# A change to a kernel

A Trainium2 kernel in Tile for eight cores. Each change is traced through the code before it is run; then its result is given, and at the end why.

## The reference

~~~python
import jax, jax.numpy as jnp
from jax import lax
import numpy as np
D_MODEL = 1024
BATCH = 1
SEQ = 512
DEPTH = 2
CHUNK = 64
N_MIXERS = 2
N_CONV_LAYERS = (DEPTH + 1) // 2
N_SSD_LAYERS = DEPTH // 2
N_MOD = 6
EPS = 1e-6
SC_WIDTH = 3
M_EXPAND = 2
M_D_INNER = M_EXPAND * D_MODEL
M_HEAD_DIM = 64
M_N_HEADS = M_D_INNER // M_HEAD_DIM
M_N_GROUPS = 8
M_HEADS_PER_GROUP = M_N_HEADS // M_N_GROUPS
M_D_STATE = 128
M_CONV_WIDTH = 4
M_CONV_DIM = M_D_INNER + 2 * M_N_GROUPS * M_D_STATE
M_IN_DIM = M_D_INNER + M_CONV_DIM + M_N_HEADS
SSD_CHUNK = CHUNK
D_FF = -(-8 * D_MODEL // (3 * 256)) * 256
kernel_name = "hybrid_shortconv_ssd_streaming_trunk"
def rms_normalize(x):
    xf = x.astype(jnp.float32)
    xf = xf * lax.rsqrt(jnp.mean(xf * xf, axis=-1, keepdims=True) + EPS)
    return xf.astype(x.dtype)
def rmsnorm(x, g):
    return rms_normalize(x) * g
def causal_depthwise_conv(x, w):
    k_width = w.shape[0]
    s = x.shape[1]
    xp = jnp.pad(x, ((0, 0), (k_width - 1, 0), (0, 0)))
    y = w[0] * xp[:, 0:s]
    for k in range(1, k_width):
        y = y + w[k] * xp[:, k:k + s]
    return y
def short_conv_mixer(h, w_in, conv_w, w_out):
    b_gate, c_gate, v = jnp.split(h @ w_in, 3, axis=-1)
    u = causal_depthwise_conv(c_gate * v, conv_w)
    return (b_gate * u) @ w_out
def ssd_chunked(xh, dt, a, bm, cm):
    bsz, s, g, r, p = xh.shape
    n = bm.shape[-1]
    nc, l = s // SSD_CHUNK, SSD_CHUNK
    dtype = xh.dtype
    xdt = (xh * dt[..., None].astype(dtype)).reshape(bsz, nc, l, g, r, p)
    bm = bm.reshape(bsz, nc, l, g, n)
    cm = cm.reshape(bsz, nc, l, g, n)
    cs = jnp.cumsum((dt * a).reshape(bsz, nc, l, g, r), axis=2)
    causal = jnp.tril(jnp.ones((l, l), dtype=bool))[None, None, :, :, None, None]
    seg = cs[:, :, :, None] - cs[:, :, None]
    decay = jnp.exp(jnp.where(causal, seg, -jnp.inf)).astype(dtype)
    cb = jnp.einsum('bclgn,bcsgn->bclsg', cm, bm)
    y_diag = jnp.einsum('bclsgr,bcsgrp->bclgrp', cb[..., None] * decay, xdt)
    decay_to_end = jnp.exp(cs[:, :, -1:] - cs).astype(dtype)
    states = jnp.einsum('bclgn,bclgr,bclgrp->bcgrpn', bm, decay_to_end, xdt)
    chunk_decay = jnp.exp(cs[:, :, -1]).astype(dtype)
    def step(state, inp):
        st, dec = inp
        return state * dec[..., None, None] + st, state
    h0 = jnp.zeros((bsz, g, r, p, n), dtype)
    _, prev = lax.scan(step, h0, (jnp.moveaxis(states, 1, 0), jnp.moveaxis(chunk_decay, 1, 0)))
    prev = jnp.moveaxis(prev, 0, 1)
    y_off = jnp.einsum('bclgn,bcgrpn,bclgr->bclgrp', cm, prev, jnp.exp(cs).astype(dtype))
    return (y_diag + y_off).reshape(bsz, s, g, r, p)
def ssd_mixer(h, w_in, conv_w, conv_b, dt_bias, a_log, d_skip, norm_g, w_out):
    bsz, s, _ = h.shape
    g, r, p, n = M_N_GROUPS, M_HEADS_PER_GROUP, M_HEAD_DIM, M_D_STATE
    z, xbc, dt_raw = jnp.split(h @ w_in, [M_D_INNER, M_D_INNER + M_CONV_DIM], axis=-1)
    xbc = jax.nn.silu(causal_depthwise_conv(xbc, conv_w) + conv_b)
    xs, bm, cm = jnp.split(xbc, [M_D_INNER, M_D_INNER + g * n], axis=-1)
    xs = xs.reshape(bsz, s, g, r, p)
    bm = bm.reshape(bsz, s, g, n)
    cm = cm.reshape(bsz, s, g, n)
    dt = jax.nn.softplus(dt_raw.astype(jnp.float32) + dt_bias.astype(jnp.float32)).reshape(bsz, s, g, r)
    a = -jnp.exp(a_log.astype(jnp.float32)).reshape(g, r)
    y = ssd_chunked(xs, dt, a, bm, cm) + d_skip.reshape(g, r)[:, :, None] * xs
    y = y.reshape(bsz, s, M_D_INNER) * jax.nn.silu(z)
    y = rms_normalize(y.reshape(bsz, s, g, M_D_INNER // g)).reshape(bsz, s, M_D_INNER) * norm_g
    return y @ w_out
def swiglu_ffn(h, w_in, w_out):
    gate, up = jnp.split(h @ w_in, 2, axis=-1)
    return (jax.nn.silu(gate) * up) @ w_out
def setup_float32(seed: int = 0) -> dict:
    key = jax.random.key(0)
    ks = jax.random.split(key, 20)
    f32 = jnp.float32
    nrm = lambda k, shape, scale: jax.random.normal(k, shape, f32) * scale
    dt_init = jnp.exp(jax.random.uniform(ks[11], (N_SSD_LAYERS, M_N_HEADS), f32,
                                         np.log(1e-3), np.log(1e-1)))
    return {
        "x": nrm(ks[0], (BATCH, SEQ, D_MODEL), 1.0),
        "c": nrm(ks[1], (BATCH, D_MODEL), 1.0),
        "ada_w": nrm(ks[2], (D_MODEL, DEPTH * N_MOD * D_MODEL), 0.5 * D_MODEL ** -0.5),
        "ada_b": nrm(ks[3], (DEPTH * N_MOD * D_MODEL,), 0.02),
        "norm_g": 1.0 + nrm(ks[4], (DEPTH, 4, D_MODEL), 0.02),
        "a_w_in": nrm(ks[5], (N_CONV_LAYERS, D_MODEL, 3 * D_MODEL), D_MODEL ** -0.5),
        "a_conv_w": nrm(ks[6], (N_CONV_LAYERS, SC_WIDTH, D_MODEL), SC_WIDTH ** -0.5),
        "a_w_out": nrm(ks[7], (N_CONV_LAYERS, D_MODEL, D_MODEL), D_MODEL ** -0.5),
        "m_w_in": nrm(ks[8], (N_SSD_LAYERS, D_MODEL, M_IN_DIM), D_MODEL ** -0.5),
        "m_conv_w": nrm(ks[9], (N_SSD_LAYERS, M_CONV_WIDTH, M_CONV_DIM), M_CONV_WIDTH ** -0.5),
        "m_conv_b": nrm(ks[10], (N_SSD_LAYERS, M_CONV_DIM), 0.02),
        "m_dt_bias": dt_init + jnp.log(-jnp.expm1(-dt_init)),
        "m_a_log": jnp.log(jax.random.uniform(ks[12], (N_SSD_LAYERS, M_N_HEADS), f32, 1.0, 16.0)),
        "m_d": 1.0 + nrm(ks[13], (N_SSD_LAYERS, M_N_HEADS), 0.1),
        "m_norm_g": 1.0 + nrm(ks[14], (N_SSD_LAYERS, M_D_INNER), 0.02),
        "m_w_out": nrm(ks[15], (N_SSD_LAYERS, M_D_INNER, D_MODEL), M_D_INNER ** -0.5),
        "f_w_in": nrm(ks[16], (DEPTH, D_MODEL, 2 * D_FF), D_MODEL ** -0.5),
        "f_w_out": nrm(ks[17], (DEPTH, D_FF, D_MODEL), D_FF ** -0.5),
    }
def reference_float32(x, c, ada_w, ada_b, norm_g, a_w_in, a_conv_w, a_w_out, m_w_in, m_conv_w,
              m_conv_b, m_dt_bias, m_a_log, m_d, m_norm_g, m_w_out, f_w_in, f_w_out):
    bsz = x.shape[0]
    mod = (jax.nn.silu(c) @ ada_w + ada_b).reshape(bsz, DEPTH, 2, 3, D_MODEL)
    for i in range(DEPTH):
        j = i // N_MIXERS
        shift, scale, gate = (mod[:, i, 0, k][:, None, :] for k in range(3))
        h = rmsnorm(x, norm_g[i, 0]) * (1.0 + scale) + shift
        if i % N_MIXERS == 0:
            y = short_conv_mixer(h, a_w_in[j], a_conv_w[j], a_w_out[j])
        else:
            y = ssd_mixer(h, m_w_in[j], m_conv_w[j], m_conv_b[j], m_dt_bias[j], m_a_log[j],
                          m_d[j], m_norm_g[j], m_w_out[j])
        x = x + gate * rmsnorm(y, norm_g[i, 1])
        shift, scale, gate = (mod[:, i, 1, k][:, None, :] for k in range(3))
        h = rmsnorm(x, norm_g[i, 2]) * (1.0 + scale) + shift
        y = swiglu_ffn(h, f_w_in[i], f_w_out[i])
        x = x + gate * rmsnorm(y, norm_g[i, 3])
    return x
_drawn_inputs = setup_float32
def setup_float32(seed=0):
    import zlib
    import numpy as np
    out = dict(_drawn_inputs(seed))
    spreads = {}
    factors = {'norm_g': 2.715, 'm_conv_b': 8.0, 'm_d': 28.264, 'm_norm_g': 42.831}
    for name, (base, spread) in spreads.items():
        noise = np.random.default_rng([zlib.crc32(name.encode()), seed]).standard_normal(out[name].shape)
        drawn = base * np.exp(spread * noise) if base else spread * noise
        out[name] = __import__('jax').numpy.asarray(drawn.astype(out[name].dtype))
    for name, factor in factors.items():
        out[name] = (out[name] * factor).astype(out[name].dtype)
    return out
def setup_inputs():
    return {k: jnp.asarray(v).astype(jnp.bfloat16) for k, v in setup_float32(0).items()}
def reference(**inputs):
    out = reference_float32(**{k: v.astype(jnp.float32) for k, v in inputs.items()})
    return jax.tree.map(lambda v: v.astype(jnp.bfloat16), out)
~~~

## The kernel

This version passes the check below. Parts that the changes do not touch are left out, as marked.

~~~python
from concourse import mybir, bass
F32 = mybir.dt.float32
BF = mybir.dt.bfloat16
I32 = mybir.dt.int32
ALU = mybir.AluOpType
ACTF = mybir.ActivationFunctionType
AX = mybir.AxisListType
G8 = [list(range(8))]
ET = mybir.EngineType
CORES = ("core_a", "core_b", "hbm")
P = 128
T = 512
NPC = 2
PT = T // NPC
ST = PT // 8
CH = 128
NCH = PT // CH
# ... lines 18 to 36 left out
        self.alts, self.lat, self.banks, self.ready, self.idx, self.rdma = alts, lat, banks, ready, idx, rdma
# ... lines 38 to 40 left out
class Bank:
    def __init__(self):
        self.uses, self.left, self.end, self.id = 0, 0, 0.0, None
class Plan:
    def __init__(self):
        self.ops, self.writer, self.readers, self.base, self.sub = [], {}, {}, "", ""
    def op(self, eng, dur, rd, wr, fn, lat=0.0, banks=(), ready=0.0, rdma=0.0):
        return self.flex({eng: (dur, fn)}, rd, wr, lat, banks, ready, rdma)
# ... lines 49 to 83 left out
    def run(self, start, nbanks, busy, window, lead, idle=None):
        wait = {o: len(o.preds) for o in self.ops}
        ready = {o: max(o.ready, start) for o in self.ops}
# ... lines 87 to 95 left out
        while cand:
# ... lines 97 to 137 left out
            for n in o.succs:
                ready[n] = max(ready[n], done + n.preds[o])
# ... lines 140 to 143 left out
def kernel(tc, ins, outs):
# ... lines 145 to 147 left out
    V, A, PE, PL, SP = nc.vector, nc.scalar, nc.tensor, nc.gpsimd, nc.sync
    with ExitStack() as es:
        es.enter_context(nc.allow_low_precision("bf16 matmul operands"))
        es.enter_context(nc.allow_non_contiguous_dma("small vectors"))
        const = es.enter_context(tc.tile_pool(name="const", bufs=1))
        wp = es.enter_context(tc.tile_pool(name="w", bufs=1))
        big = es.enter_context(tc.tile_pool(name="big", bufs=1))
        wk = es.enter_context(tc.tile_pool(name="wk", bufs=1))
        psum = es.enter_context(tc.tile_pool(name="psum", bufs=1, space=bass.MemoryType.PSUM))
# ... lines 157 to 159 left out
        cvec = const.tile([P, 1], BF, name="cvec")
        v1 = const.tile([96, P], BF, name="v1")
        v2 = const.tile([96, P], BF, name="v2")
        with tc.manual_schedule(engines={ET.Activation}):
            A.dma_start(out=cvec[:], in_=ins["c"][0, :].rearrange("(p o) -> p o", o=1))
            A.preload_act_table_set("natural_log_exp_and_others")
            A.dma_start(out=v1[:], in_=ins["ada_b"][:].rearrange("(j q) -> j q", q=P))
            A.dma_start(out=v2[0:64, :], in_=ins["norm_g"][:, :, :].rearrange("i n (f q) -> (i n f) q", q=P))
            A.dma_start(out=v2[64:67, :], in_=ins["a_conv_w"][0, :, :])
        pid = SP.partition_id()
# ... lines 170 to 172 left out
        def load(out, in_):
            i = SP.dma_start(out=out, in_=in_)
            if len(queue) >= depth[0]:
                tc.add_manual_dep(i.ins, queue[-depth[0]].ins.name,
# ... lines 177 to 179 left out
            if mixing[0]:
                issue_small()
        smalls = []
        def small(out, in_):
            smalls.append((out, in_))
        def issue_small():
            if smalls:
                o, i = smalls.pop(0)
                SP.dma_start(out=o, in_=i)
        for k in range(2):
            small(v2[67 + 4 * k:71 + 4 * k, :],
                         ins["m_conv_w"][0, :, bass.ds(pid * 256 + k * P, P)])
        for k in range(2):
# ... lines 193 to 203 stand in the diff
        small(alog[:], ins["m_a_log"][0:1, :].to_broadcast([P, 4]))
        dsk = const.tile([P, 2], BF, name="dsk")
        dv = ins["m_d"][0, :].rearrange("(b h) -> h b", h=2)
        for h in range(2):
            small(dsk[64 * h:64 * h + 64, :], dv[h:h + 1, :].to_broadcast([64, 2]))
        ada = wp.tile([P, 96, P], BF, name="ada", tag="sh1")
        adav = ins["ada_w"][:, :].rearrange("p (j q) -> p j q", q=P)
        def load_ada(lo, hi):
            for j in range(lo, hi, 8):
                load(ada[:, j:j + 8, :], adav[:, j:j + 8, :])
        xboth = wp.tile([P, 8, 1024], BF, name="xboth", tag="sh0")
        xin = xboth[:, 0:4, :]
        xn = xboth[:, 4:8, :]
        xv = ins["x"][0, :, :].rearrange("(k p) d -> p k d", p=P)
# ... lines 218 to 222 left out
        for b in (1, 2, 0):
            for kh in range(2):
                load(wa[:, 4 * kh:4 * kh + 4, b, :],
                             ins["a_w_in"][0, 512 * kh:512 * kh + 512, bass.ds(pid * P + b * 1024, P)].rearrange("(k p) q -> p k q", p=P))
# ... lines 227 to 232 left out
        load(wao[:], ins["a_w_out"][0, :, :].rearrange("p (f q) -> p f q", q=P))
        depth[0] = 3
        xo = const.tile([ST * NPC, 1024], BF, name="xo")
        for q in range(NPC):
            load(xo[q * ST:(q + 1) * ST, :], ins["x"][0, bass.ds(pid * ST + q * PT, ST), :])
        wfi, wfo = [], []
        def load_ffn(i):
            w = wp.tile([P, 8, 2, FF], BF, name=f"wfi{i}")
            for kh in range(2):
                for b in range(2):
                    load(w[:, 4 * kh:4 * kh + 4, b, :],
                                 ins["f_w_in"][i, 512 * kh:512 * kh + 512, bass.ds(pid * FF + b * 2816, FF)].rearrange("(k p) q -> p k q", p=P))
            wo = wp.tile([P, 3, 1024], BF, name=f"wfo{i}")
            for k in range(2):
                load(wo[:, k, :], ins["f_w_out"][i, k * P:(k + 1) * P, :])
            load(wo[0:96, 2, :], ins["f_w_out"][i, 256:352, :])
# ... lines 249 to 256 left out
        def wmcol(lo, n, off):
            for kh in range(2):
                load(wm[:, 4 * kh:4 * kh + 4, lo:lo + n],
                             ins["m_w_in"][0, 512 * kh:512 * kh + 512, bass.ds(off, n)].rearrange("(k p) q -> p k q", p=P))
        wmcol(0, 256, pid * 256)
        wmcol(256, 4, pid * 4 + 6144)
        wmcol(516, 128, pid * 128 + 4096)
        wmcol(644, 128, pid * 128 + 5120)
        wmcol(260, 256, pid * 256 + 2048)
        depth[0] = 1
        wmo = wp.tile([P, 2, 1024], BF, name="wmo")
        for k in range(2):
            load(wmo[:, k, :], ins["m_w_out"][0, k * P:(k + 1) * P, :])
        load_ffn(1)
        while smalls:
            issue_small()
        ident = const.tile([P, P], BF, name="ident")
        PL.memset(ident[:], 0.0)
        PL.affine_select(out=ident[:], in_=ident[:], compare_op=ALU.not_equal, fill=1.0, base=0,
                         pattern=[[-1, P]], channel_multiplier=1)
        ident8 = const.tile([P, P], BF, name="ident8")
        V.tensor_scalar(out=ident8[:], in0=ident[:], scalar1=0.125, scalar2=None, op0=ALU.mult)
        onesm = const.tile([P, P], BF, name="onesm")
# ... lines 280 to 295 stand in the diff
                                 pattern=[[1, P]], channel_multiplier=-1)
        def rsqrt(dst, ms, tmp):
            A.activation(out=tmp, in_=ms, func=ACTF.Ln, bias=epsc[:])
            A.activation(out=dst, in_=tmp, func=ACTF.Exp, scale=-0.5)
        def sigmoid(t, src):
            A.activation(out=t, in_=src, func=ACTF.Exp, scale=-1.0)
            A.activation(out=t, in_=t, func=ACTF.Ln, bias=1.0)
            A.activation(out=t, in_=t, func=ACTF.Exp, scale=-1.0)
        csg = const.tile([P, 1], F32, name="csg")
        with tc.high_priority():
            sigmoid(csg[:], cvec[:])
        sc = const.tile([P, 1], BF, name="sc")
        PL.tensor_tensor(out=sc[:], in0=csg[:], in1=cvec[:], op=ALU.mult)
        vt = const.tile([P, 192], F32, name="vt")
        modt = const.tile([P, 96], F32, name="modt")
        allps = {}
        def mod_dot(lo, hi, pm):
            PE.matmul(pm[:, 0:hi - lo], lhsT=v1[:], rhs=ident8[0:96, lo:hi], start=True, stop=False)
            for j in range(lo, hi):
                PE.matmul(pm[:, j - lo:j - lo + 1], lhsT=ada[:, j, :], rhs=sc[:], start=False, stop=j == hi - 1)
        def mod_share(lo, hi):
            n = hi - lo
            allps[lo] = const.tile([P, 8, n], F32, name=f"allp{lo}")
# ... lines 319 to 321 left out
        parts = {lo: const.tile([P, hi - lo], F32, name=f"part{lo}") for lo, hi in ((0, 16), (16, 40), (40, 96))}
        def mod_fin(lo, hi):
            at = max(k for k in allps if k <= lo)
            V.tensor_reduce(out=modt[:, lo:hi], in_=allps[at][:, :, lo - at:hi - at].rearrange("p r j -> p j r"), axis=AX.X, op=ALU.add)
        def vec_transpose():
            pv = bank(1, BF)
            PE.transpose(pv[:, 0:67], v2[0:67, :], ident[0:67, 0:67])
            V.tensor_copy(vt[:, 96:163], pv[:, 0:67])
        Sv = const.tile([P, 4, 8], F32, name="Sv")
        Gv = const.tile([P, 4, 8], F32, name="Gv")
# ... lines 332 to 336 left out
        def mod_pre(L):
            V.scalar_tensor_tensor(out=Sv[:, L, :], in0=modj(L, 1), scalar=1.0, in1=ng(L, 0), op0=ALU.add, op1=ALU.mult)
        def mod_post(L):
            V.tensor_tensor(out=Gv[:, L, :], in0=modj(L, 2), in1=ng(L, 1), op=ALU.mult)
        hfull = [big.tile([P, 8, 8, ST], BF, name=f"h{q}") for q in range(NPC)]
        xr = [big.tile([P, 8, ST], F32, name=f"xr{q}") for q in range(NPC)]
        dga = const.tile([P, 3, P], BF, name="dga")
        ssq = const.tile([P, 4], F32, name="ssq")
        rst = const.tile([P, 4], F32, name="rst")
        rlt = const.tile([P, 4], F32, name="rlt")
        def xhat(k):
            V.tensor_scalar(out=xn[:, k, :], in0=xin[:, k, :], scalar1=rst[:, k:k + 1], scalar2=None, op0=ALU.mult)
        def flip(q):
            for fh in range(2):
                pt = bank(2 + 2 * q + fh, BF)
                for i in range(4):
                    f = 4 * fh + i
                    for kk in range(2):
                        PE.transpose(pt[:, i * 256 + kk * P:i * 256 + (kk + 1) * P], xn[:, 2 * q + kk, f * P:(f + 1) * P], ident[:])
                pts[q, fh] = pt
        def first_h(q, f):
            o = hin[q][f // 4][:, f % 4, :]
            s = pts[q, f // 4][:, (f % 4) * 256:(f % 4 + 1) * 256]
            if f // 4:
                A.activation(out=o, in_=s, func=ACTF.Identity, scale=Sv[:, 0, f:f + 1], bias=modt[:, f:f + 1])
            else:
                V.tensor_scalar(out=o, in0=s, scalar1=Sv[:, 0, f:f + 1], scalar2=modt[:, f:f + 1],
                                op0=ALU.mult, op1=ALU.add)
# ... lines 365 to 392 left out
        COL = 0.00053
        def pv_(b, dt=F32):
            return bank(b.id, dt)
# ... lines 396 to 448 left out
        def chain(L, q):
# ... lines 450 to 463 left out
            op("DVE", 0.34, [py, mk], [f"cgy{q}"], lambda: V.tensor_tensor(out=cgy[q][:], in0=pyv(), in1=bcf(Gv[:, L, :]), op=ALU.mult))
# ... lines 465 to 484 left out
                        op("DVE", 0.6, [fin], [f"os{q}{h}"], lambda fin=fin: V.tensor_copy(osd[q][:, 512:1024], pv_(fin, BF)[0:ST, 0:512]))
# ... lines 486 to 496 left out
            op("DVE", 0.34, [f"cgy{q}", f"crs{q}"], [f"ct1{q}"],
               lambda: V.tensor_tensor(out=ct1[q][:], in0=cgy[q][:], in1=bct(crs[q][:]), op=ALU.mult))
            op("DVE", 0.34, [f"ct1{q}", mk2], [f"hs{q}"],
               lambda: V.tensor_tensor(out=hs[q][:], in0=ct1[q][:], in1=bcf(modj(L + 1, 0)), op=ALU.add))
# ... lines 501 to 506 left out
            op("POOL", 0.1, [f"hs{q}"], [f"h{q}"], send, rdma=1.46)
# ... lines 508 to 510 left out
        def op_proj(q, w, n=P, ready=0.0):
            b = Bank()
            plan.sub = "p"
            op("PE", COL * PT * 8, [f"h{q}"], [b], lambda: proj(pv_(b)[0:n, 0:PT], q, w), banks=(b,), ready=ready)
            plan.sub = ""
            return b
        def start(q):
            bs = [Bank(), Bank()]
            if q:
                op("ACT", 1.0, [], ["sq2"], lambda: sqa(2), ready=9.2)
                op("DVE", 1.15, [], ["sq3"], lambda: sqv(3), ready=10.0)
# ... lines 522 to 524 left out
            def flips(fh):
                pts[q, fh] = pt = pv_(bs[fh], BF)
                for i in range(4):
                    for kk in range(2):
                        PE.transpose(pt[:, i * 256 + kk * P:i * 256 + (kk + 1) * P],
                                     xn[:, 2 * q + kk, (4 * fh + i) * P:(4 * fh + i + 1) * P], ident[:])
            for fh in range(2):
                if q:
                    op("PE", 0.45, [f"xn{2 * q}", f"xn{2 * q + 1}"], [bs[fh]], lambda fh=fh: flips(fh), banks=(bs[fh],))
            if not q:
                for k in range(3):
                    op("DVE", 0.165, [], [f"dga{k}"], lambda k=k: V.tensor_scalar(
                        out=dga[:, k, :], in0=ident[:], scalar1=vt[:, 160 + k:161 + k], scalar2=None, op0=ALU.mult))
# ... lines 538 to 542 left out
        def extras():
            b, b2, b3, b4 = Bank(), Bank(), Bank(), Bank()
            op("PE", 0.55, [], [b], lambda: mod_dot(16, 40, pv_(b)), banks=(b,), ready=13.7)
            op("DVE", 0.1, [b], ["part16"], lambda: V.tensor_copy(parts[16][:], pv_(b)[:, 0:24]))
            op("POOL", 0.1, ["part16"], ["allp16"], lambda: mod_share(16, 40), rdma=0.3)
            op("DVE", 0.25, ["allp16"], ["modg"], lambda: (mod_fin(16, 24), mod_post(0)))
            op("DVE", 0.35, ["allp16", "modg"], ["mod1"], lambda: (mod_fin(24, 40), mod_pre(1)))
            def rows():
                for f in range(8):
                    PE.transpose(pv_(b2, BF)[:, f * 64:(f + 1) * 64], xo[:, f * P:(f + 1) * P], ident[0:64, 0:64])
            op("PE", 0.5, [], [b2], rows, banks=(b2,), ready=17.0)
            for q in range(NPC):
                op("DVE", 0.33, [b2], [f"xr{q}"], lambda q=q: V.tensor_copy(
                    xr[q][:], pv_(b2, BF)[:, 0:512].rearrange("p (f t) -> p f t", t=64)[:, :, q * ST:(q + 1) * ST]))
        def extras2():
            b, b2 = Bank(), Bank()
            op("PE", 1.4, [], [b], lambda: mod_dot(40, 96, pv_(b)), banks=(b,), ready=36.0)
            op("DVE", 0.1, [b], ["part40"], lambda: V.tensor_copy(parts[40][:], pv_(b)[:, 0:56]))
# ... lines 561 to 570 stand in the diff
                                                             scalar2=None, op0=ALU.mult))
            op("DVE", 0.1, ["vm"], ["dskf"], lambda: V.tensor_copy(dskf[:], dsk[:]))
            for i in range(2):
                op("DVE", 0.165, ["dskf"], [f"dgd{i}"],
                   lambda b=i: V.tensor_scalar(out=dgd[:, b, :], in0=ident[:], scalar1=dskf[:, b:b + 1], scalar2=None, op0=ALU.mult))
            op("ACT", 0.1, ["vm"], ["na0"], lambda: A.activation(out=na[:], in_=alog[:], func=ACTF.Exp))
            op("DVE", 0.1, ["na0"], ["na"], lambda: V.tensor_scalar(out=na[:], in0=na[:], scalar1=-1.0, scalar2=None, op0=ALU.mult))
            op("DVE", 0.05, [], ["pre0"], lambda: V.memset(pre[:, :, 0:3], 0.0))
        cv = big.tile([P, 2 + T], BF, name="cv")
        csb = [wk.tile([P, PT], BF, name=f"csb{q}") for q in range(NPC)]
        bsb = [wk.tile([P, PT], BF, name=f"bsb{q}") for q in range(NPC)]
        bu = [wk.tile([P, PT], BF, name=f"bu{q}") for q in range(NPC)]
        def conv_mixer(q):
            def proj0(b, s):
# ... lines 585 to 587 left out
            bc, bv, bb, b4 = Bank(), Bank(), Bank(), Bank()
            op("PE", 0.95, hk, [bc], lambda: proj0(bc, 1), banks=(bc,))
            op("ACT", 0.27, [bc], [f"csb{q}"], lambda: A.copy(csb[q][:], pv_(bc)[:, 0:PT]))
            op("PE", 0.95, hk, [bv], lambda: proj0(bv, 2), banks=(bv,))
            op("DVE", 0.34, [bv, f"csb{q}"], [f"cv{q}"],
               lambda: V.tensor_tensor(out=cv[:, 2 + q * PT:2 + (q + 1) * PT], in0=pv_(bv)[:, 0:PT], in1=csb[q][:], op=ALU.mult))
            op("PE", 0.95, hk, [bb], lambda: proj0(bb, 0), banks=(bb,))
            op("ACT", 0.27, [bb], [f"bsb{q}"], lambda: A.copy(bsb[q][:], pv_(bb)[:, 0:PT]))
            def taps():
                for k in range(3):
                    PE.matmul(pv_(b4)[:, 0:PT], lhsT=dga[:, k, :], rhs=cv[:, q * PT + k:q * PT + k + PT], start=k == 0, stop=k == 2)
            op("PE", 0.34, [f"cv{i}" for i in range(q + 1)] + [f"dga{k}" for k in range(3)], [b4], taps, banks=(b4,))
            op("DVE", 0.34, [b4, f"bsb{q}"], [f"bu{q}"],
               lambda: V.tensor_tensor(out=bu[q][:], in0=pv_(b4)[:, 0:PT], in1=bsb[q][:], op=ALU.mult))
# ... lines 602 to 604 left out
        def ffn(i, q):
            for m in range(3):
                n = 128 if m < 2 else 96
                rdy = (24.0 if m == 0 else 0.0) if i == 0 else 0.0
                bg = op_proj(q, lambda k, m=m, n=n: wfi[i][:, k, 0, m * P:m * P + n], n, rdy)
                th = fth[m][0:n, :]
                op("ACT", 0.27, [bg], [f"fth{m}"], lambda bg=bg, th=th, n=n: A.activation(out=th, in_=pv_(bg)[0:n, 0:PT], func=ACTF.Exp, scale=-1.0))
                op("ACT", 0.31, [], [f"fth{m}"], lambda th=th: A.activation(out=th, in_=th, func=ACTF.Ln, bias=1.0))
                op("ACT", 0.31, [], [f"fth{m}"], lambda th=th: A.activation(out=th, in_=th, func=ACTF.Exp, scale=-1.0))
                bu_ = op_proj(q, lambda k, m=m, n=n: wfi[i][:, k, 1, m * P:m * P + n], n)
                op("DVE", 0.34, [bg], [f"fth{m}"],
                   lambda bg=bg, th=th, n=n: V.tensor_tensor(out=th, in0=th, in1=pv_(bg)[0:n, 0:PT], op=ALU.mult))
                op("DVE", 0.34, [bu_, f"fth{m}"], [f"gu{q}.{m}"],
                   lambda b=bu_, th=th, n=n, m=m: V.tensor_tensor(out=gu[q][0:n, m, :], in0=th, in1=pv_(b)[0:n, 0:PT], op=ALU.mult))
            blocks = []
            for m in range(3):
# ... lines 621 to 627 stand in the diff
        dskf = const.tile([P, 2], F32, name="dskf")
        pre = big.tile([P, 4, 4 + T], BF, name="pre")
        xbc = big.tile([P, 4, T], BF, name="xbc")
# ... lines 631 to 640 stand in the diff
        sy2 = [wk.tile([P, 256], BF, name=f"sy2{c}") for c in range(NCH)]
        def ssd(q):
            t0 = q * PT
            n = 4 * NCH
            def wt(name, shape, dt=F32):
                return wk.tile(shape, dt, name=f"{name}{q}")
            hc = ys[q][:].rearrange("p r f t -> p (r f t)").rearrange("p (f c) -> p f c", f=8)
            yk = [f"ys{q}.{i}" for i in range(4)]
            for r in range(NCH):
                op("DVE", 0.34, [f"h{q}"], yk, lambda r=r: V.tensor_copy(
                    hc[:, :, r * CH:(r + 1) * CH].rearrange("p f (r t) -> p f r t", t=ST),
                    hfull[q][:, 4 * r:4 * r + 4, :, :].rearrange("p r f t -> p f r t")))
            for b in (2, 3, 0, 1):
                bk = op_proj(q, lambda k, b=b: wm[:, k, 260 + b * P:260 + (b + 1) * P])
                cp = lambda f, b=b, bk=bk: f(pre[:, b, 3 + t0:3 + t0 + PT], pv_(bk)[:, 0:PT])
                flex({"ACT": (0.27, lambda cp=cp: cp(A.copy)), "DVE": (0.33, lambda cp=cp: cp(V.tensor_copy))}, [bk, "pre0"], [f"pre{b}.{q}"])
            bz, bc = [Bank() for _ in range(NCH)], Bank()
            sz = wt("ssz", [P, NCH, PT], BF)
            for c in range(NCH):
                def zs(c=c):
                    for k in range(8):
                        PE.matmul(pv_(bz[c])[:, 0:260], lhsT=hc[:, k, c * CH:(c + 1) * CH], rhs=wm[:, k, 0:260],
# ... lines 663 to 669 stand in the diff
                op("DVE", 0.08, [bz[c]], [K(f"dx{c}.")], lambda c=c: V.tensor_tensor(
                    out=dx[:, c, :], in0=pv_(bz[c])[:, 256:260], in1=dtb[:], op=ALU.add))
            op("DVE", 0.08, [K("dx0."), K("dx1.")], [K("ab")], lambda: V.scalar_tensor_tensor(
                out=ab[:], in0=dx[:], scalar=-1.0, in1=dx[:], op0=ALU.mult, op1=ALU.max))
            op("ACT", 0.1, [], [K("ab")], lambda: A.activation(out=ab[:], in_=ab[:], func=ACTF.Exp, scale=-1.0))
            op("ACT", 0.1, [], [K("ab")], lambda: A.activation(out=ab[:], in_=ab[:], func=ACTF.Ln, bias=1.0))
            op("DVE", 0.08, [K("ab"), K("dx0."), K("dx1.")], [K("dt")], lambda: V.scalar_tensor_tensor(
                out=dt[:], in0=dx[:], scalar=1e-30, in1=ab[:], op0=ALU.max, op1=ALU.add))
# ... lines 678 to 685 stand in the diff
            op("PE", 0.4, [K("da"), "trif"], [bc], cums, banks=(bc,))
            op("DVE", 0.08, [bc, K("ldt")], [K("bE")], lambda: V.tensor_tensor(out=bE[:], in0=ldt[:], in1=pv_(bc)[:, 0:n], op=ALU.subtract))
            op("DVE", 0.08, [bc, K("bE")], [K("dte")], lambda: V.tensor_tensor(out=dte[:], in0=pv_(bc)[:, n:2 * n], in1=bE[:], op=ALU.add))
            op("ACT", 0.08, [bc], [K("ecd")], lambda: A.activation(
                out=ecd[:].rearrange("p a c h -> p (a c h)"), in_=pv_(bc)[:, 0:2 * n], func=ACTF.Exp))
            op("ACT", 0.1, [K("dte")], [K("wst")], lambda: A.activation(out=wst[:].rearrange("p c h -> p (c h)"), in_=dte[:], func=ACTF.Exp))
            E = wt("sE", [P, NCH, 4, P], BF)
# ... lines 693 to 706 stand in the diff
            for b2 in (1, 0):
                bk = Bank()
                for i in range(2):
                    b = 2 * b2 + i
# ... lines 711 to 723 stand in the diff
                op("ACT", 0.31, [], [f"sth1{c}"], lambda t=t: A.activation(out=t, in_=t, func=ACTF.Ln, bias=1.0))
                op("ACT", 0.31, [], [f"sth1{c}"], lambda t=t: A.activation(out=t, in_=t, func=ACTF.Exp, scale=-1.0))
                op("DVE", 0.34, [bz[c], f"sth1{c}"], [K("sz") + f".{c}"], lambda c=c, t=t: V.tensor_tensor(
                    out=sz[:, c, :], in0=t, in1=pv_(bz[c])[:, 0:PT], op=ALU.mult))
            ss, rl, rg = wt("sss", [P, NCH]), wt("srl", [P, NCH]), wt("srg", [P, NCH])
            yz, yt, yn = wt("syz", [P, NCH, 256], BF), wt("syt", [P, NCH, 256], BF), wt("syn", [P, 2, PT], BF)
            bn = Bank()
            for c in range(NCH):
                tc0 = t0 + c * CH
                first = q == 0 and c == 0
                last = q == NPC - 1 and c == NCH - 1
                Kc = lambda s, c=c: f"{s}{q}{c}"
# ... lines 736 to 749 stand in the diff
                if not last:
                    op("POOL", 0.6, [Kc("sxb"), K("wst")], [f"xw.{c}"], lambda c=c, xb_=xb_, xw=xw: PL.tensor_tensor(
                        out=xw[:], in0=xb_[:, 0:256].rearrange("p (h e) -> p h e", h=4),
                        in1=wst[:, c, :].unsqueeze(2).to_broadcast([P, 4, 64]), op=ALU.mult))
                def ymm(c=c, by=by, M=M, xb_=xb_, first=first, tc0=tc0):
                    Y = pv_(by)
                    for b in range(2):
                        PE.matmul(Y[:, b * P:(b + 1) * P], lhsT=xbc[:, b, tc0:tc0 + CH], rhs=dgd[:, b, :], start=b == 0, stop=b == 1)
                    for h in range(4):
                        PE.matmul(Y[:, h * 64:(h + 1) * 64], lhsT=M[:, h, :], rhs=xb_[:, h * 64:(h + 1) * 64], start=False,
                                  stop=True, skip_group_check=True)
# ... lines 761 to 767 stand in the diff
                        pv_(bs)[:, 0:256], lhsT=xb_[:, 256:384], rhs=xw[:].rearrange("p h e -> p (h e)"), start=True, stop=True), banks=(bs,))
                    if first:
                        op("DVE", 0.33, [bs], ["state"], lambda bs=bs: V.tensor_copy(
                            state[:], pv_(bs)[:, 0:256].rearrange("p (h e) -> p h e", h=4)))
                    else:
                        op("DVE", 0.34, [K("ecd")], ["state"], lambda c=c: V.tensor_tensor(
                            out=state[:], in0=state[:], in1=ecd[:, 1, c, :].unsqueeze(2).to_broadcast([P, 4, 64]), op=ALU.mult))
                        op("DVE", 0.34, [bs], ["state"], lambda bs=bs: V.tensor_tensor(
                            out=state[:], in0=state[:], in1=pv_(bs)[:, 0:256].rearrange("p (h e) -> p h e", h=4), op=ALU.add))
                    op("POOL", 0.35, ["state"], ["stateb"], lambda: PL.tensor_copy(stateb[:], state[:]))
                if first:
                    op("DVE", 0.34, [by, K("sz") + f".{c}"], [Kc("yz")], lambda c=c, by=by: V.tensor_tensor(
                        out=yz[:, c, :], in0=pv_(by)[:, 0:256], in1=sz[:, c, :], op=ALU.mult))
                else:
                    op("DVE", 0.34, [by, K("ecd")], [f"y1.{c}"], lambda c=c, by=by, y1=y1: V.tensor_tensor(
                        out=y1[:].rearrange("p (h e) -> p h e", h=4), in0=pv_(by)[:, 256:512].rearrange("p (h e) -> p h e", h=4),
                        in1=ecd[:, 0, c, :].unsqueeze(2).to_broadcast([P, 4, 64]), op=ALU.mult))
                    op("DVE", 0.34, [by, f"y1.{c}"], [f"y2.{c}"], lambda by=by, y1=y1, y2=y2: V.tensor_tensor(
                        out=y2[:], in0=y1[:], in1=pv_(by)[:, 0:256], op=ALU.add))
                    op("DVE", 0.2, [f"y2.{c}", K("sz") + f".{c}"], [Kc("yz")], lambda c=c, y2=y2: V.tensor_tensor(
                        out=yz[:, c, :], in0=y2[:], in1=sz[:, c, :], op=ALU.mult))
                op("ACT", 0.4, [Kc("yz")], [Kc("yt"), Kc("ss")], lambda c=c: A.activation(
                    out=yt[:, c, :], in_=yz[:, c, :], func=ACTF.Square, scale=1.0 / 16.0, accum_out=ss[:, c:c + 1]))
                op("ACT", 0.19, [Kc("ss")], [Kc("rl")], lambda c=c: A.activation(out=rl[:, c:c + 1], in_=ss[:, c:c + 1], func=ACTF.Ln, bias=epsc[:]))
                op("ACT", 0.1, [Kc("rl")], [Kc("rg")], lambda c=c: A.activation(out=rg[:, c:c + 1], in_=rl[:, c:c + 1], func=ACTF.Exp, scale=-0.5))
                op("DVE", 0.2, [Kc("yz"), Kc("rg")], [Kc("yt")], lambda c=c: V.tensor_scalar(
                    out=yt[:, c, :], in0=yz[:, c, :], scalar1=rg[:, c:c + 1], scalar2=None, op0=ALU.mult))
                def back(c=c):
                    for b in range(2):
                        PE.transpose(pv_(bn, BF)[:, b * PT + c * CH:b * PT + (c + 1) * CH], yt[:, c, b * P:(b + 1) * P], ident[:])
                op("PE", 0.15, [Kc("yt")], [bn], back, banks=() if c else (bn,))
            op("ACT", 0.36, [bn], [K("yn0")], lambda: A.activation(out=yn[:, 0, :], in_=pv_(bn, BF)[:, 0:PT], func=ACTF.Copy, scale=vm[:, 16:17]))
            op("DVE", 0.26, [bn], [K("yn1")], lambda: V.tensor_scalar(
                out=yn[:, 1, :], in0=pv_(bn, BF)[:, PT:2 * PT], scalar1=vm[:, 17:18], scalar2=None, op0=ALU.mult))
            y_partial(q, [(lambda f, b=b: wmo[:, b, f * P:(f + 1) * P], yn[:, b, :], [K(f"yn{b}")]) for b in range(2)])
        DEPTH4 = 4
        plan.base = "s0"
        start(0)
        plan.base = "s1"
        start(1)
        for L in range(DEPTH4):
            for q in range(NPC):
                plan.base = f"m{L}.{q}"
                if L == 0:
                    conv_mixer(q)
                    if q == 0:
                        plan.base = "x1"
# ... lines 815 to 819 left out
            for q in range(NPC):
                plan.base = f"c{L}.{q}"
                chain(L, q)
                if L == 0 and q == 0:
                    plan.base = "x2"
                    extras2()
        def idle(n, i):
            for _ in range(n):
                PE.matmul(bank(i)[:, 0:256], lhsT=ident[:], rhs=wa[:, 0:2, 0, :], start=True, stop=True)
# ... lines 829 to 833 left out
~~~

## The check

Each version is built for the chip and then run in the instruction-level simulator with its race detector on. The run must end, and the outputs must be finite and agree with the reference within bounds. A version can fail by a data race, a semaphore race, a deadlock, NaN or inf, wrong values, a read of memory that it has not written, or a refusal by the build. The simulator fills memory that was never written with NaN and refuses most reads of bytes that still belong to an earlier tile. Tile gives a tile its slot at its first write; tiles of one tag take their slots in the order in which the code first writes them, while other ready work may be reordered; a deadlock over slots is found when the kernel is built. The race detector takes semaphore waits and drains, with what follows from them, as order. Queue order serves between TensorE's matmuls and transposes, except in the row-tile case below; on another engine it does not order a compute instruction's write after an earlier compute instruction's read, whatever the distance. It also counts as data races, when nothing orders them, two engines on one PSUM bank and 32-partition quadrant, reads included; two matmuls from different row tiles of one tiling mode into one bank and quadrant; and two Pool instructions in which different Q7 cores both read or both write the same 16 partitions, the cores being counted from each operand's start partition. A wait on an engine's compute instruction covers its earlier compute instructions. Most reads of SBUF or PSUM bytes last written under another tensor's name are refused, padding included.

## Change 1, to the kernel above

~~~diff
--- before.py
+++ after.py
@@ -193,11 +193,9 @@
             small(v2[75 + 4 * k:79 + 4 * k, :],
                          ins["m_conv_w"][0, :, bass.ds(pid * P + 2048 + 1024 * k, P)])
         small(v2[83:85, :], ins["m_norm_g"][0, :].rearrange("(j q) -> j q", q=P))
-        cb0 = const.tile([1, 4, P], BF, name="cb0")
-        small(cb0[0:1, 0:2, :],
-                     ins["m_conv_b"][0:1, bass.ds(pid * 256, 256)].rearrange("o (j q) -> o j q", q=P))
+        small(v2[85:87, :], ins["m_conv_b"][0, bass.ds(pid * 256, 256)].rearrange("(j q) -> j q", q=P))
         for k in range(2):
-            small(cb0[0:1, 2 + k, :], ins["m_conv_b"][0:1, bass.ds(pid * P + 2048 + 1024 * k, P)])
+            small(v2[87 + k:88 + k, :], ins["m_conv_b"][0:1, bass.ds(pid * P + 2048 + 1024 * k, P)])
         dtb = const.tile([P, 4], BF, name="dtb")
         small(dtb[:], ins["m_dt_bias"][0:1, :].to_broadcast([P, 4]))
         alog = const.tile([P, 4], BF, name="alog")
@@ -280,16 +278,19 @@
         V.memset(onesm[:], 1.0 / 1024.0)
         onesf = const.tile([P, P], F32, name="onesf")
         V.memset(onesf[:], 1.0)
-        onesr = const.tile([1, PT], BF, name="onesr")
-        V.memset(onesr[:], 1.0)
         epsc = const.tile([P, 1], F32, name="epsc")
         V.memset(epsc[:], EPS)
         trif = const.tile([P, P], F32, name="trif")
         trib = const.tile([P, P], BF, name="trib")
         neg = const.tile([P, 4, P], BF, name="neg")
+        sel = const.tile([40, 8, P], BF, name="sel")
         def ssd_consts():
             PL.affine_select(out=trif[:], in_=onesf[:], compare_op=ALU.is_ge, fill=0.0, base=0,
                              pattern=[[1, P]], channel_multiplier=-1)
+            PL.memset(sel[:], 0.0)
+            for b in (0, -32):
+                PL.affine_select(out=sel[:], in_=sel[:], compare_op=ALU.not_equal, fill=1.0, base=b,
+                                 pattern=[[-1, 8], [0, P]], channel_multiplier=1)
             PL.memset(neg[:], 0.0)
             for h in range(4):
                 PL.affine_select(out=neg[:, h, :], in_=neg[:, h, :], compare_op=ALU.is_ge, fill=-1e30, base=0,
@@ -561,10 +562,11 @@
             op("POOL", 0.1, ["part40"], ["allp40"], lambda: mod_share(40, 96), rdma=0.64)
             op("DVE", 1.2, ["allp40"], ["mod2"],
                lambda: (mod_fin(40, 96), mod_post(1), mod_pre(2), mod_post(2), mod_pre(3), mod_post(3)))
-            op("POOL", 1.5, [], ["trif"], ssd_consts, ready=35.0)
+            op("POOL", 4.0, [], ["trif"], ssd_consts, ready=35.0)
             op("DVE", 0.15, ["trif"], ["trib"], lambda: V.tensor_copy(trib[:], trif[:]))
-            op("PE", 0.1, [], [b2], lambda: PE.transpose(pv_(b2, BF)[:, 0:85], v2[0:85, :], ident[0:85, 0:85]), banks=(b2,), ready=38.0)
-            op("DVE", 0.1, [b2], ["vm"], lambda: V.tensor_copy(vm[:], pv_(b2, BF)[:, 67:85]))
+            op("PE", 0.1, [], [b2], lambda: PE.transpose(pv_(b2, BF)[:, 0:89], v2[0:89, :], ident[0:89, 0:89]), banks=(b2,), ready=38.0)
+            op("DVE", 0.1, [b2], ["vm"], lambda: V.tensor_copy(vm[:], pv_(b2, BF)[:, 67:89]))
+            op("DVE", 0.1, ["vm"], ["ncb"], lambda: V.tensor_scalar(out=ncb[:], in0=vm[:, 18:22], scalar1=-1.0, scalar2=None, op0=ALU.mult))
             for i in range(16):
                 op("DVE", 0.165, ["vm"], [f"dgm{i // 4}"] if i % 4 == 3 else [f"dgm{i // 4}.{i}"],
                    lambda b=i // 4, k=i % 4: V.tensor_scalar(out=dgm[:, b, k, :], in0=ident[:], scalar1=vm[:, 4 * b + k:4 * b + k + 1],
@@ -621,7 +623,8 @@
                 n = 128 if m < 2 else 96
                 blocks.append((lambda f, m=m, n=n: wfo[i][0:n, m, f * P:(f + 1) * P], gu[q][0:n, m, :], [f"gu{q}.{m}"]))
             y_partial(q, blocks)
-        vm = const.tile([P, 18], F32, name="vm")
+        vm = const.tile([P, 22], F32, name="vm")
+        ncb = const.tile([P, 4], F32, name="ncb")
         dgm = const.tile([P, 4, 4, P], BF, name="dgm")
         dgd = const.tile([P, 2, P], BF, name="dgd")
         na = const.tile([P, 4], F32, name="na")
@@ -631,10 +634,6 @@
         state = big.tile([P, 4, 64], F32, name="state")
         stateb = big.tile([P, 4, 64], BF, name="stateb")
         sth = [wk.tile([P, 2 * PT], F32, name=f"sth{i}") for i in range(2)]
-        def op_sig(b, t, key):
-            op("ACT", 0.48, [b], [key], lambda: A.activation(out=t, in_=pv_(b), func=ACTF.Exp, scale=-1.0))
-            op("ACT", 0.52, [], [key], lambda: A.activation(out=t, in_=t, func=ACTF.Ln, bias=1.0))
-            op("ACT", 0.52, [], [key], lambda: A.activation(out=t, in_=t, func=ACTF.Exp, scale=-1.0))
         sM = [wk.tile([P, 4, P], BF, name=f"sM{c}") for c in range(NCH)]
         sxw = [wk.tile([P, 4, 64], BF, name=f"sxw{c}") for c in range(NCH)]
         sy1 = [wk.tile([P, 256], F32, name=f"sy1{c}") for c in range(NCH)]
@@ -663,7 +662,8 @@
                                   start=k == 0, stop=k == 7)
                 op("PE", COL * PT * 8, yk, [bz[c]], zs, banks=(bz[c],))
             dx, ab, dt, ldt = wt("sdx", [P, NCH, 4]), wt("sab", [P, NCH, 4]), wt("sdt", [P, NCH, 4]), wt("sldt", [P, n])
-            da, dah, dal = wt("sda", [P, NCH, 4]), wt("sdah", [P, NCH, 4], BF), wt("sdal", [P, NCH, 4], BF)
+            da, dap, dal = wt("sda", [P, NCH, 4]), wt("sdap", [P, 40], BF), wt("sdal", [P, 40], BF)
+            csr = wt("scsr", [40, P], BF)
             ecd, bE, dte, wst = wt("secd", [P, 2, NCH, 4]), wt("sbE", [P, n]), wt("sdte", [P, n]), wt("swst", [P, NCH, 4])
             K = lambda s: f"{s}{q}"
             for c in range(NCH):
@@ -678,8 +678,20 @@
             op("ACT", 0.1, [K("dt")], [K("ldt")], lambda: A.activation(out=ldt[:], in_=dt[:].rearrange("p c h -> p (c h)"), func=ACTF.Ln))
             op("DVE", 0.08, [K("dt"), "na"], [K("da")], lambda: V.tensor_tensor(
                 out=da[:], in0=dt[:], in1=na[:].unsqueeze(1).to_broadcast([P, NCH, 4]), op=ALU.mult))
-            op("DVE", 0.08, [K("da")], [K("dah")], lambda: V.tensor_copy(dah[:], da[:]))
-            op("DVE", 0.08, [K("da"), K("dah")], [K("dal")], lambda: V.tensor_tensor(out=dal[:], in0=da[:], in1=dah[:], op=ALU.subtract))
+            op("POOL", 0.2, [], [K("pad")], lambda: (PL.memset(dap[:], 0.0), PL.memset(dal[:], 0.0)))
+            daf = da[:].rearrange("p c h -> p (c h)")
+            op("DVE", 0.16, [K("da"), K("pad")], [K("dah")], lambda: (V.tensor_copy(dap[:, 0:n], daf), V.tensor_copy(dap[:, 32:32 + n], daf)))
+            op("DVE", 0.16, [K("da"), K("dah")], [K("dal")], lambda: (
+                V.tensor_tensor(out=dal[:, 0:n], in0=daf, in1=dap[:, 0:n], op=ALU.subtract),
+                V.tensor_tensor(out=dal[:, 32:32 + n], in0=daf, in1=dap[:, 32:32 + n], op=ALU.subtract)))
+            br = Bank()
+            def rows():
+                PE.matmul(pv_(br)[0:40, 0:P], lhsT=dap[:], rhs=trib[:], start=True, stop=False)
+                PE.matmul(pv_(br)[0:40, 0:P], lhsT=dal[:], rhs=trib[:], start=False, stop=True)
+            op("PE", 0.15, [K("dah"), K("dal"), "trib"], [br], rows, banks=(br,))
+            op("DVE", 0.2, [br], [K("csr0")], lambda: V.tensor_copy(csr[:], pv_(br)[0:40, 0:P]))
+            op("DVE", 0.2, [br, K("csr0")], [K("csr")], lambda: V.tensor_tensor(
+                out=csr[32:40, :], in0=pv_(br)[32:40, 0:P], in1=csr[32:40, :], op=ALU.subtract))
             def cums():
                 PE.matmul(pv_(bc)[:, 0:n], lhsT=trif[:], rhs=da[:].rearrange("p c h -> p (c h)"), start=True, stop=True)
                 PE.matmul(pv_(bc)[:, n:2 * n], lhsT=onesf[:], rhs=da[:].rearrange("p c h -> p (c h)"), start=True, stop=True)
@@ -693,14 +705,11 @@
             for c in range(NCH):
                 bp = Bank()
                 def decays(c=c, bp=bp):
-                    pcs = pv_(bp)
                     for h in range(4):
-                        o = pcs[:, h * P:(h + 1) * P]
-                        PE.matmul(o, lhsT=dah[:, c, h:h + 1].to_broadcast([P, P]), rhs=trib[:], start=h == 0, stop=False)
-                        PE.matmul(o, lhsT=dal[:, c, h:h + 1].to_broadcast([P, P]), rhs=trib[:], start=False, stop=h == 3)
-                    PE.matmul(pcs, lhsT=ident[:], rhs=neg[:].rearrange("p h l -> p (h l)"), start=False, stop=True,
+                        PE.matmul(pv_(bp)[:, h * P:(h + 1) * P], lhsT=sel[:, 4 * c + h, :], rhs=csr[:], start=h == 0, stop=h == 3)
+                    PE.matmul(pv_(bp), lhsT=ident[:], rhs=neg[:].rearrange("p h l -> p (h l)"), start=False, stop=True,
                               skip_group_check=True)
-                op("PE", 0.85, [K("dah"), K("dal"), "trib", "trif"], [bp], decays, banks=(bp,))
+                op("PE", 0.56, [K("csr"), "trif"], [bp], decays, banks=(bp,))
                 for h in range(4):
                     op("ACT", 0.25, [bp, K("bE")], [f"E{q}{c}{h}"], lambda c=c, h=h, bp=bp: A.activation(
                         out=E[:, c, h, :], in_=pv_(bp)[:, h * P:(h + 1) * P], func=ACTF.Exp, bias=bE[:, 4 * c + h:4 * c + h + 1]))
@@ -711,13 +720,18 @@
                     def taps(b=b, i=i, bk=bk):
                         for k in range(4):
                             PE.matmul(pv_(bk)[:, i * PT:(i + 1) * PT], lhsT=dgm[:, b, k, :], rhs=pre[:, b, t0 + k:t0 + k + PT],
-                                      start=k == 0, stop=False)
-                        PE.matmul(pv_(bk)[:, i * PT:(i + 1) * PT], lhsT=cb0[:, b, :], rhs=onesr[:], start=False, stop=True)
-                    op("PE", COL * PT * 5, [f"pre{b}.{x}" for x in range(q + 1)] + [f"dgm{b}"] + [f"dgm{b}.{4 * b + x}" for x in range(3)], [bk], taps, banks=() if i else (bk,))
-                op_sig(bk, sth[0][:], "sth0")
-                op("DVE", 0.6, [bk, "sth0"], [f"xbc{b2}.{q}"], lambda b2=b2, bk=bk: V.tensor_tensor(
-                    out=xbc[:, 2 * b2:2 * b2 + 2, t0:t0 + PT], in0=sth[0][:].rearrange("p (b t) -> p b t", b=2),
-                    in1=pv_(bk).rearrange("p (b t) -> p b t", b=2), op=ALU.mult))
+                                      start=k == 0, stop=k == 3)
+                    op("PE", COL * PT * 4, [f"pre{b}.{x}" for x in range(q + 1)] + [f"dgm{b}"] + [f"dgm{b}.{4 * b + x}" for x in range(3)], [bk], taps, banks=() if i else (bk,))
+                t = sth[0]
+                for i in range(2):
+                    op("ACT", 0.27, [bk, "ncb"], ["sth0" if i else "sth0a"], lambda b=2 * b2 + i, i=i, bk=bk, t=t: A.activation(
+                        out=t[:, i * PT:(i + 1) * PT], in_=pv_(bk)[:, i * PT:(i + 1) * PT], func=ACTF.Exp, scale=-1.0, bias=ncb[:, b:b + 1]))
+                op("ACT", 0.52, ["sth0a"], ["sth0"], lambda t=t: A.activation(out=t[:], in_=t[:], func=ACTF.Ln, bias=1.0))
+                op("ACT", 0.52, ["sth0a"], ["sth0"], lambda t=t: A.activation(out=t[:], in_=t[:], func=ACTF.Exp, scale=-1.0))
+                for i in range(2):
+                    op("DVE", 0.34, [bk, "sth0", "sth0a", "vm"], [f"xbc{b2}.{q}" if i else f"xbc{b2}a.{q}"], lambda b=2 * b2 + i, i=i, bk=bk, t=t: V.scalar_tensor_tensor(
+                        out=xbc[:, b, t0:t0 + PT], in0=pv_(bk)[:, i * PT:(i + 1) * PT], scalar=vm[:, 18 + b:19 + b],
+                        in1=t[:, i * PT:(i + 1) * PT], op0=ALU.add, op1=ALU.mult))
             for c in range(NCH):
                 t = sth[1][:, c * PT:(c + 1) * PT]
                 op("ACT", 0.27, [bz[c]], [f"sth1{c}"], lambda c=c, t=t: A.activation(out=t, in_=pv_(bz[c])[:, 0:PT], func=ACTF.Exp, scale=-1.0))
@@ -736,14 +750,14 @@
                 cbs, xb_ = wt(f"scb{c}", [P, P], BF), wt(f"sxb{c}", [P, 3 * P], BF)
                 M, xw, y1, y2 = sM[c], sxw[c], sy1[c], sy2[c]
                 b1, b2_, by = Bank(), Bank(), Bank()
-                op("PE", 0.08, [f"xbc1.{q}"], [b1], lambda b1=b1, tc0=tc0: PE.matmul(
+                op("PE", 0.08, [f"xbc1.{q}", f"xbc1a.{q}"], [b1], lambda b1=b1, tc0=tc0: PE.matmul(
                     pv_(b1)[:, 0:P], lhsT=xbc[:, 2, tc0:tc0 + CH], rhs=xbc[:, 3, tc0:tc0 + CH], start=True, stop=True), banks=(b1,))
                 cp = lambda f, b1=b1, cbs=cbs: f(cbs[:], pv_(b1)[:, 0:P])
                 flex({"ACT": (0.16, lambda cp=cp: cp(A.copy)), "DVE": (0.2, lambda cp=cp: cp(V.tensor_copy))}, [b1], [Kc("cbs")])
                 def flip3(b2_=b2_, tc0=tc0):
                     for b in (2, 0, 1):
                         PE.transpose(pv_(b2_, BF)[:, b * P:(b + 1) * P], xbc[:, b, tc0:tc0 + CH], ident[:])
-                op("PE", 0.22, [f"xbc1.{q}", f"xbc0.{q}"], [b2_], flip3, banks=(b2_,))
+                op("PE", 0.22, [f"xbc1a.{q}", f"xbc0.{q}", f"xbc0a.{q}"], [b2_], flip3, banks=(b2_,))
                 op("DVE", 0.46, [b2_], [Kc("sxb")], lambda b2_=b2_, xb_=xb_: V.tensor_copy(xb_[:], pv_(b2_, BF)[:, 0:384]))
                 op("DVE", 0.34, [f"E{q}{c}{h}" for h in range(4)] + [Kc("cbs")], [f"M.{c}"], lambda c=c, M=M, cbs=cbs: V.tensor_tensor(
                     out=M[:], in0=E[:, c], in1=cbs[:].unsqueeze(1).to_broadcast([P, 4, P]), op=ALU.mult))
@@ -761,7 +775,7 @@
                     if not first:
                         PE.matmul(Y[:, 256:512], lhsT=xbc[:, 3, tc0:tc0 + CH], rhs=stateb[:].rearrange("p h e -> p (h e)"),
                                   start=False, stop=True, skip_group_check=True)
-                op("PE", 0.45, [f"M.{c}", Kc("sxb"), f"xbc0.{q}", f"xbc1.{q}", "dgd0", "dgd1"] + ([] if first else ["stateb"]), [by], ymm, banks=(by,))
+                op("PE", 0.45, [f"M.{c}", Kc("sxb"), f"xbc0.{q}", f"xbc0a.{q}", f"xbc1.{q}", "dgd0", "dgd1"] + ([] if first else ["stateb"]), [by], ymm, banks=(by,))
                 if not last:
                     bs = Bank()
                     op("PE", 0.15, [Kc("sxb"), f"xw.{c}"], [bs], lambda bs=bs, xb_=xb_, xw=xw: PE.matmul(
~~~

### Trace

1. Hunks in order.
- H1: `cb0` goes. The four conv bias rows are DMAed into `v2` rows 85:87, 87 and 88.
- H2: `onesr` goes. `sel` [40, 8, 128] BF is added, filled on Pool inside `ssd_consts`.
- H3: the `v2` transpose widens from 85 to 89 rows, `vm` takes PSUM columns 67:89, and a new op makes `ncb`.
- H4: `vm` becomes [P, 22]; `ncb` [P, 4] F32 is added.
- H5: `op_sig` goes.
- H6: `dah` becomes `dap` [P, 40]; `dal` becomes [P, 40]; `csr` [40, P] BF is added.
- H7: Pool memsets the pads; DVE fills columns 0:8 and 32:40; a new bank `br` takes two matmuls; two DVE ops make `csr`.
- H8: `decays` uses `sel` and `csr`, K = 40.
- H9: the bias matmul goes; sigmoid is done with an ACT bias; `xbc` is written per block with keys `xbc{b2}a` and `xbc{b2}`.
- H10, H11: readers of `xbc` gain the new keys.

2. H1 rows. Loop k=0,1 writes 67:71 and 71:75, then 75:79 and 79:83; norm_g takes 83:85; the bias takes 85:87, then `v2[87 + k:88 + k, :]` gives 87 and 88. With 0:64 and 64:67 from the Activation queue, rows 0..88 are all written and none twice. `v2` has 96 rows. The source `ins["m_conv_b"][0, bass.ds(pid * 256, 256)]` reshaped is [2, 128], and the k rows are [1, 128] on both sides. The number of `small` calls is the same, and `while smalls: issue_small()` drains them. The early transpose reads only `v2[0:67, :]`, and the new DMAs lie beyond that.

3. H3 columns. Transposed column 67 becomes `vm` column 0, so taps are 0..15, norm_g rows 83,84 are columns 16,17, and bias rows 85..88 are 18..21. 89 − 67 = 22 matches `vm`. Does an odd width of 89 lose data? The Trainium skill's PSUM page says 2-byte transposes write slot pairs and a partnerless last slot is paired with zero; columns 0..88 keep their addresses and column 89 is not read. The DVE read starts at byte 134, a multiple of 2, which is legal for a bf16 read. `ident[0:89, 0:89]` fits K = 89.

4. H4 closures. `ncb` and `vm` are assigned in `kernel` before `extras2()` is called in the loop at the end, so the late binding resolves. `ncb` reads `vm[:, 18:22]` after key "vm".

5. `sel`. Value is base + p − j with the P dim at step 0. `not_equal` keeps the input where the value is nonzero, else writes 1. Base 0 gives ones at p = j, base −32 at p = 32 + j, j = 0..7, the second pass keeping the first. All three Pool instructions start at partition 0, so each Q7 core touches its own 16 partitions. `sel` is set within the op that writes "trif", and `decays` reads "trif".

6. `dap` and `dal`. n = 4·NCH = 8 with PT = 256, CH = 128. Pool zeroes all 40 columns of both before DVE writes: "dah" reads `K("pad")`, and "dal" follows "dah". Columns 8..31 stay zero. Each q has its own tiles through `wt`. The subtractions take two SBUF inputs both starting at partition 0, so the DVE quadrant warning does not apply.

7. `rows`. lhsT `dap` [128, 40], rhs `trib` [128, 128], out [40, 128], 512 bytes of one bank. out[m, l] = sum over k ≤ l of dap[k, m], since `trib` is 1 where l ≥ k. Rows 0..7 and 32..39 are the cumulative sums for column 4c+h; rows 8..31 are exact zeros. First start=True, then False, so the second adds. M = 40 sets bits on the whole second quadrant, but only rows 0:40 are read, and any later user of the bank begins with its own start.

8. `csr`. The copy rounds all 40 rows to bf16. Then `out=csr[32:40, :], in0=pv_(br)[32:40, 0:P], in1=csr[32:40, :]` leaves the residue. Is it legal? One PSUM input and one SBUF input, both at partition 32, same-shape in-place output. Order is key `csr0` in the plan, and Tile traces the read after write. The bank is still held, as this op reads `br`. `br` needs no other bank to be released, so it adds no circular bank wait.

9. `decays`. lhsT `sel[:, 4 * c + h, :]` is [40, 128], rhs `csr[:]` [40, 128]: each output row s gets csr[j, l] + csr[32+j, l] = cs at l, j = 4c+h, from 0 (c=0,h=0) to 7 (c=1,h=3). Zero weights meet only finite rows, all written by step 8, so no NaN arises. h=0 clears the bank's bits; h=1..3 find bits clear in their columns and overwrite; the mask matmul adds everywhere. Precision: hi plus lo keeps about 2^-17 of |cs|; for |cs| near 1000 that is under 0.01 in the exponent, below or near bf16 rounding of `E`, and large only where sums are large. `bE` still uses the fp32 sums from `cums`.

10. Row tiles. K = 40 matmuls and the K = 128 mask matmul share bank `bp`. Could this be a row-tile conflict? The four K = 40 ones all start at row 0, so they are the same row tile; the mask covers the full array, which is not another row tile of the same tiling mode. The check names only different row tiles of one mode, and MATMULs complete in program order on the TensorE page. Nothing follows.

11. Conv taps. `stop=k == 3` ends the group after four. For i=1 the start clears the bank's bits, but group i=0 is complete, and its data stays. Exp ops for both halves are added after both taps, and read `bk`, so they wait for the second writer.

12. Sigmoid. exp(−x − b) with `bias=ncb[:, b:b + 1]`, ln(1+t), exp(−·) gives sigmoid(x+b); DVE then forms (x+b)·t with `scalar=vm[:, 18 + b:19 + b]`. One PSUM input, one SBUF input, fp32 scalar: legal. Keys: i=0 writes "sth0a", i=1 writes "sth0"; Ln reads "sth0a" and rewrites "sth0". Can the next pair's exp (b2=0, i=0) overwrite `t` too soon in plan order? Its write to "sth0a" comes after that key's readers, Ln, Exp and both DVE ops; the i=1 exp comes after the readers of "sth0". The body of `flex` is left out, but the removed `op_sig` with empty read lists needed the same write-after-write edge, and each emitted access to `sth[0]` is also ordered by Tile.

13. Readers. b2=1: `xbc1a` is block 2, `xbc1` block 3; b2=0: `xbc0a` is block 0, `xbc0` block 1. The b1 matmul uses 2 and 3 and lists both. `flip3` uses 2, 0, 1 and lists `xbc1a`, `xbc0`, `xbc0a`. `ymm` uses 0, 1, 3 and lists `xbc0`, `xbc0a`, `xbc1`. No reader is short of a key.

14. Removed names. `cb0`, `onesr`, `op_sig`, `dah` have no printed use left. Space: `sel` adds 2 KiB per partition, `csr` and the pads under 1 KiB, against about 1.5 KiB freed; the growth is small and the total cannot be formed.

15. Weighing. No fault stands. The riskiest new access is the K = 40 read of `csr` with its unused rows 8..31; it is closed by `PL.memset(dap[:], 0.0), PL.memset(dal[:], 0.0)` followed by the full copy `V.tensor_copy(csr[:], pv_(br)[0:40, 0:P])`. Residual doubt lies in the unprinted scheduler and in the tolerance on the split sums. The forecast is a pass.

Verdict before the run: it passes the check (chance of passing: 88 in 100).

### Result

The version passed the check.

## Why change 1 passed

A near version produced NaN or inf:

~~~text
concourse.bass_interp.WorkerFailure: Worker process crashed during simulation: 1 (exit code 1), 2 (exit code 1), 3 (exit code 1), 4 (exit code 1), 5 (exit code 1), 6 (exit code 1), 7 (exit code 1), 8 (exit code 1)
Worker 1 raised bass_rust.NonfiniteError: dt.float32@bank7_116_set:[[512, 128], [1, 128]]_acted has 106 nonfinite elements, 0.64697265625%
(The other workers' errors are in this exception's `raised`, and on stderr.)
~~~

From that version to this one (the hunks that bear on the fault; one other is left out):

~~~diff
--- before.py
+++ after.py
@@ -283,4 +283,5 @@
         trif = const.tile([P, P], F32, name="trif")
         trib = const.tile([P, P], BF, name="trib")
+        neg = const.tile([P, 4, P], BF, name="neg")
         sel = const.tile([40, 8, P], BF, name="sel")
         def ssd_consts():
@@ -291,4 +292,8 @@
                 PL.affine_select(out=sel[:], in_=sel[:], compare_op=ALU.not_equal, fill=1.0, base=b,
                                  pattern=[[-1, 8], [0, P]], channel_multiplier=1)
+            PL.memset(neg[:], 0.0)
+            for h in range(4):
+                PL.affine_select(out=neg[:, h, :], in_=neg[:, h, :], compare_op=ALU.is_ge, fill=-1e30, base=0,
+                                 pattern=[[1, P]], channel_multiplier=-1)
         def rsqrt(dst, ms, tmp):
             A.activation(out=tmp, in_=ms, func=ACTF.Ln, bias=epsc[:])
@@ -703,10 +708,10 @@
                     for h in range(4):
                         PE.matmul(pv_(bp)[:, h * P:(h + 1) * P], lhsT=sel[:, 4 * c + h, :], rhs=csr[:], start=h == 0, stop=h == 3)
-                op("PE", 0.3, [K("csr"), "trif"], [bp], decays, banks=(bp,))
+                    PE.matmul(pv_(bp), lhsT=ident[:], rhs=neg[:].rearrange("p h l -> p (h l)"), start=False, stop=True,
+                              skip_group_check=True)
+                op("PE", 0.56, [K("csr"), "trif"], [bp], decays, banks=(bp,))
                 for h in range(4):
                     op("ACT", 0.25, [bp, K("bE")], [f"E{q}{c}{h}"], lambda c=c, h=h, bp=bp: A.activation(
                         out=E[:, c, h, :], in_=pv_(bp)[:, h * P:(h + 1) * P], func=ACTF.Exp, bias=bE[:, 4 * c + h:4 * c + h + 1]))
-                op("POOL", 1.0, [f"E{q}{c}{h}" for h in range(4)], [f"Em{q}{c}"], lambda c=c: PL.affine_select(
-                    out=E[:, c], in_=E[:, c], compare_op=ALU.is_ge, fill=0.0, base=0, pattern=[[0, 4], [1, P]], channel_multiplier=-1))
             for b2 in (1, 0):
                 bk = Bank()
@@ -755,5 +760,5 @@
                 op("PE", 0.22, [f"xbc1a.{q}", f"xbc0.{q}", f"xbc0a.{q}"], [b2_], flip3, banks=(b2_,))
                 op("DVE", 0.46, [b2_], [Kc("sxb")], lambda b2_=b2_, xb_=xb_: V.tensor_copy(xb_[:], pv_(b2_, BF)[:, 0:384]))
-                op("DVE", 0.34, [f"Em{q}{c}", Kc("cbs")], [f"M.{c}"], lambda c=c, M=M, cbs=cbs: V.tensor_tensor(
+                op("DVE", 0.34, [f"E{q}{c}{h}" for h in range(4)] + [Kc("cbs")], [f"M.{c}"], lambda c=c, M=M, cbs=cbs: V.tensor_tensor(
                     out=M[:], in0=E[:, c], in1=cbs[:].unsqueeze(1).to_broadcast([P, 4, P]), op=ALU.mult))
                 if not last:
~~~

The place most easily broken is the exponent above the diagonal. `E` is exp of row l's cumulative sum plus `bE`, which holds ldt minus row s's sum, so for l < s the exponent is a positive span of decay plus ldt and can pass what exp can return in fp32. The line that keeps it finite is the mask matmul in `decays`, `PE.matmul(pv_(bp), lhsT=ident[:], rhs=neg[:].rearrange("p h l -> p (h l)"), start=False, stop=True,`. It adds -1e30 where l < s before the ACT op applies `func=ACTF.Exp`, so those elements become 0.

It lands as an addition because the four `sel`/`csr` matmuls write every column of the bank first: `start=h == 0` clears the bits, h = 1 to 3 overwrite clear columns, and the mask then accumulates. That is the PSUM page's rule.

The near version drops that matmul and zeroes the upper triangle only afterwards, with a Pool `affine_select` on `E`. Its run stopped at the activation result itself: a [128 x 128] block of a PSUM bank, suffixed `_acted`, with 106 nonfinite of 16384 elements (0.647%). That shape fits one head's Exp; the instruction is likely that one, since the message does not name it. The check counts non-finite values on the way, so a later select cannot help.

On a chip. No chip run of this version is shown, and a pass in the simulator leaves that open.

The trace in hindsight. The forecast was right. Step 9 decided it in part: "the mask matmul adds everywhere" is true, but the trace never asked what exp would meet without that mask, so the largest risk stayed unexamined.

Step 14's bound, "`csr` and the pads under 1 KiB", can be recounted. Over two q, `csr` is 512 bytes, and `dap` and `dal` are 320 bytes where `dah` and `dal` were 64, a growth of 256; padded to 32 bytes, 80 becomes 96, so new pads are 384 and the total of `csr` plus pads is 896. The quoted bound therefore holds.

The pass settles step 15's doubts on the scheduler and the tolerance. Step 12 rested on the left-out `flex`.

To carry over. When a change rebuilds the decay exponent of a causal chunk, check that the mask is added before the exp, and that the matmul adding it finds every column of the bank already written in that group; a select after the exp comes too late for a check on non-finite values.
